# Last part of the down projection: eight final halves taken token tile by token tile, separate split buffers for the last four, and a reordered output tail

A Trainium2 kernel in raw Bass, reviewed for correctness before it was run.

## The reference

~~~python
import math
import jax, jax.numpy as jnp
from jax import lax
import numpy as np
D_MODEL = 2048
BATCH = 1
SEQ = 256
DEPTH = 1
CHUNK = 64
EPS = 1e-6
SSM_EXPAND = 2
D_INNER = SSM_EXPAND * D_MODEL
SSM_HEAD_DIM = 64
SSM_HEADS = D_INNER // SSM_HEAD_DIM
SSM_GROUPS = 8
SSM_HPG = SSM_HEADS // SSM_GROUPS
SSM_STATE = 128
SSM_CONV = 4
CONV_DIM = D_INNER + 2 * SSM_GROUPS * SSM_STATE
ATTN_HEAD_DIM = 128
ATTN_Q_HEADS = 16
ATTN_KV_HEADS = 4
ATTN_QPK = ATTN_Q_HEADS // ATTN_KV_HEADS
ATTN_SCALE = ATTN_HEAD_DIM ** -0.5
IDX_HEADS = 16
IDX_HEAD_DIM = 64
IDX_SCALE = (IDX_HEAD_DIM ** -0.5) * (IDX_HEADS ** -0.5)
TOPK_MAX = 256
Q_BLOCK = 128
N_BRANCHES = 2
D_FF = 2 * D_MODEL
FFN_CONV = 3
IN_SPLITS = (D_INNER, CONV_DIM, SSM_HEADS,
             ATTN_Q_HEADS * ATTN_HEAD_DIM, ATTN_KV_HEADS * ATTN_HEAD_DIM, ATTN_KV_HEADS * ATTN_HEAD_DIM,
             IDX_HEADS * IDX_HEAD_DIM, IDX_HEAD_DIM, IDX_HEADS,
             N_BRANCHES * D_MODEL)
D_IN_PROJ = sum(IN_SPLITS)
kernel_name = "hybrid_ssd_dsa_gated_sandwich"
def rmsnorm(x, g):
    x32 = x.astype(jnp.float32)
    y = x32 * lax.rsqrt(jnp.mean(x32 * x32, axis=-1, keepdims=True) + EPS)
    return (y * g.astype(jnp.float32)).astype(x.dtype)
def causal_dwconv(x, w, b):
    k = w.shape[0]
    length = x.shape[1]
    xp = jnp.pad(x, ((0, 0), (k - 1, 0), (0, 0)))
    y = b
    for i in range(k):
        y = y + xp[:, i:i + length] * w[i]
    return y
def split_in_proj(proj):
    offsets = [int(o) for o in np.cumsum(IN_SPLITS)[:-1]]
    return jnp.split(proj, offsets, axis=-1)
def ssd_chunked(x, dt, a, bm, cm):
    b, s = x.shape[:2]
    c = s // CHUNK
    x = x.reshape(b, c, CHUNK, SSM_GROUPS, SSM_HPG, SSM_HEAD_DIM)
    dt = dt.reshape(b, c, CHUNK, SSM_GROUPS, SSM_HPG)
    bm = bm.reshape(b, c, CHUNK, SSM_GROUPS, SSM_STATE)
    cm = cm.reshape(b, c, CHUNK, SSM_GROUPS, SSM_STATE)
    a_dt = dt * a
    xdt = x * dt[..., None]
    a_cs = jnp.cumsum(a_dt, axis=2)
    cs = jnp.moveaxis(a_cs, 2, -1)
    tri = jnp.tril(jnp.ones((CHUNK, CHUNK), dtype=bool))
    decay = jnp.exp(jnp.where(tri, cs[..., :, None] - cs[..., None, :], -jnp.inf))
    cb = jnp.einsum('bclgn,bcsgn->bcgls', cm, bm)
    y_diag = jnp.einsum('bcgls,bcgrls,bcsgrp->bclgrp', cb, decay, xdt)
    decay_to_end = jnp.exp(a_cs[:, :, -1:] - a_cs)
    states = jnp.einsum('bcsgn,bcsgr,bcsgrp->bcgrpn', bm, decay_to_end, xdt)
    chunk_decay = jnp.exp(a_cs[:, :, -1])
    def step(h, inp):
        st, dec = inp
        return h * dec[..., None, None] + st, h
    h0 = jnp.zeros((b, SSM_GROUPS, SSM_HPG, SSM_HEAD_DIM, SSM_STATE), dtype=states.dtype)
    _, h_in = lax.scan(step, h0, (jnp.moveaxis(states, 1, 0), jnp.moveaxis(chunk_decay, 1, 0)))
    h_in = jnp.moveaxis(h_in, 0, 1)
    y_off = jnp.einsum('bclgn,bcgrpn,bclgr->bclgrp', cm, h_in, jnp.exp(a_cs))
    return (y_diag + y_off).reshape(b, s, SSM_GROUPS, SSM_HPG, SSM_HEAD_DIM)
def ssd_mixer(z, xbc, dt_raw, conv_w, conv_b, dt_bias, a_log, d_skip, norm_g):
    b, s, _ = z.shape
    f32 = jnp.float32
    xbc = jax.nn.silu(causal_dwconv(xbc, conv_w, conv_b))
    xs, bm, cm = jnp.split(xbc, [D_INNER, D_INNER + SSM_GROUPS * SSM_STATE], axis=-1)
    xs = xs.reshape(b, s, SSM_GROUPS, SSM_HPG, SSM_HEAD_DIM).astype(f32)
    bm = bm.reshape(b, s, SSM_GROUPS, SSM_STATE).astype(f32)
    cm = cm.reshape(b, s, SSM_GROUPS, SSM_STATE).astype(f32)
    dt = jax.nn.softplus(dt_raw.astype(f32) + dt_bias.astype(f32)).reshape(b, s, SSM_GROUPS, SSM_HPG)
    a = -jnp.exp(a_log.astype(f32)).reshape(SSM_GROUPS, SSM_HPG)
    y = ssd_chunked(xs, dt, a, bm, cm)
    y = y + d_skip.astype(f32).reshape(SSM_GROUPS, SSM_HPG)[:, :, None] * xs
    y = y.reshape(b, s, D_INNER) * jax.nn.silu(z.astype(f32))
    yg = y.reshape(b, s, SSM_GROUPS, D_INNER // SSM_GROUPS)
    yg = yg * lax.rsqrt(jnp.mean(yg * yg, axis=-1, keepdims=True) + EPS)
    y = yg.reshape(b, s, D_INNER) * norm_g.astype(f32)
    return y.astype(z.dtype)
def dsa_mixer(q, k, v, q_idx, k_idx, w_idx):
    b, s, _ = q.shape
    f32 = jnp.float32
    top_k = min(TOPK_MAX, s // 4)
    nb = s // Q_BLOCK
    q = q.reshape(b, nb, Q_BLOCK, ATTN_KV_HEADS, ATTN_QPK, ATTN_HEAD_DIM)
    k = k.reshape(b, s, ATTN_KV_HEADS, ATTN_HEAD_DIM)
    v = v.reshape(b, s, ATTN_KV_HEADS, ATTN_HEAD_DIM)
    q_idx = q_idx.reshape(b, nb, Q_BLOCK, IDX_HEADS, IDX_HEAD_DIM)
    w_idx = w_idx.reshape(b, nb, Q_BLOCK, IDX_HEADS)
    k_idx32 = k_idx.astype(f32)
    key_pos = jnp.arange(s)
    def block(args):
        blk, qb, qib, wib = args
        qpos = blk * Q_BLOCK + jnp.arange(Q_BLOCK)
        limit = (qpos // CHUNK + 1) * CHUNK
        admissible = key_pos[None, :] < limit[:, None]
        rel = jax.nn.relu(jnp.einsum('bqhd,bkd->bqhk', qib.astype(f32), k_idx32))
        score = jnp.einsum('bqhk,bqh->bqk', rel, wib.astype(f32)) * IDX_SCALE
        score = jnp.where(admissible[None], score, -jnp.inf)
        top_val, top_idx = lax.top_k(score, top_k)
        valid = jnp.isfinite(top_val)
        kg = jax.vmap(lambda kb, ib: kb[ib])(k, top_idx)
        vg = jax.vmap(lambda vb, ib: vb[ib])(v, top_idx)
        logits = jnp.einsum('bqhgd,bqkhd->bqhgk', qb, kg).astype(f32) * ATTN_SCALE
        logits = jnp.where(valid[:, :, None, None, :], logits, -jnp.inf)
        p = jax.nn.softmax(logits, axis=-1).astype(vg.dtype)
        out = jnp.einsum('bqhgk,bqkhd->bqhgd', p, vg)
        return out.reshape(b, Q_BLOCK, ATTN_Q_HEADS * ATTN_HEAD_DIM)
    xs = (jnp.arange(nb), jnp.moveaxis(q, 1, 0), jnp.moveaxis(q_idx, 1, 0), jnp.moveaxis(w_idx, 1, 0))
    out = lax.map(block, xs)
    return jnp.moveaxis(out, 0, 1).reshape(b, s, ATTN_Q_HEADS * ATTN_HEAD_DIM)
def conv_ffn(h, w_up, conv_w, conv_b, w_down):
    u = causal_dwconv(h @ w_up, conv_w, conv_b)
    g, val = jnp.split(u, 2, axis=-1)
    return (jax.nn.gelu(g, approximate=True) * val) @ w_down
def setup_inputs(seed: int = 0) -> dict:
    key = jax.random.key(seed)
    ks = jax.random.split(key, 24)
    f32 = jnp.float32
    nrm = lambda k, shape, fan_in: jax.random.normal(k, shape, f32) * (fan_in ** -0.5)
    gain = lambda k: 1.0 + 0.02 * jax.random.normal(k, (DEPTH, D_MODEL), f32)
    dt0 = jnp.exp(jax.random.uniform(ks[9], (DEPTH, SSM_HEADS), f32) * (math.log(0.1) - math.log(0.001)) + math.log(0.001))
    dt_bias = dt0 + jnp.log(-jnp.expm1(-dt0))
    a_log = jnp.log(jax.random.uniform(ks[10], (DEPTH, SSM_HEADS), f32, 1.0, 16.0))
    return {
        "x": jax.random.normal(ks[0], (BATCH, SEQ, D_MODEL), f32),
        "norm_mix_pre": gain(ks[1]),
        "norm_mix_post": gain(ks[2]),
        "norm_ffn_pre": gain(ks[3]),
        "norm_ffn_post": gain(ks[4]),
        "w_in": nrm(ks[5], (DEPTH, D_MODEL, D_IN_PROJ), D_MODEL),
        "b_gate": 0.01 * jax.random.normal(ks[6], (DEPTH, N_BRANCHES * D_MODEL), f32),
        "conv_xbc_w": nrm(ks[7], (DEPTH, SSM_CONV, CONV_DIM), SSM_CONV),
        "conv_xbc_b": 0.01 * jax.random.normal(ks[8], (DEPTH, CONV_DIM), f32),
        "dt_bias": dt_bias,
        "a_log": a_log,
        "d_skip": 1.0 + 0.02 * jax.random.normal(ks[11], (DEPTH, SSM_HEADS), f32),
        "ssm_norm": 1.0 + 0.02 * jax.random.normal(ks[12], (DEPTH, D_INNER), f32),
        "w_ssm_out": nrm(ks[13], (DEPTH, D_INNER, D_MODEL), D_INNER),
        "w_attn_out": nrm(ks[14], (DEPTH, ATTN_Q_HEADS * ATTN_HEAD_DIM, D_MODEL), ATTN_Q_HEADS * ATTN_HEAD_DIM),
        "w_mix_out": nrm(ks[15], (DEPTH, D_MODEL, D_MODEL), D_MODEL),
        "w_up": nrm(ks[16], (DEPTH, D_MODEL, 2 * D_FF), D_MODEL),
        "conv_ffn_w": nrm(ks[17], (DEPTH, FFN_CONV, 2 * D_FF), FFN_CONV),
        "conv_ffn_b": 0.01 * jax.random.normal(ks[18], (DEPTH, 2 * D_FF), f32),
        "w_down": nrm(ks[19], (DEPTH, D_FF, D_MODEL), D_FF),
    }
def reference(x, norm_mix_pre, norm_mix_post, norm_ffn_pre, norm_ffn_post, w_in, b_gate,
              conv_xbc_w, conv_xbc_b, dt_bias, a_log, d_skip, ssm_norm, w_ssm_out, w_attn_out,
              w_mix_out, w_up, conv_ffn_w, conv_ffn_b, w_down):
    for l in range(DEPTH):
        h = rmsnorm(x, norm_mix_pre[l])
        proj = h @ w_in[l]
        z, xbc, dt_raw, q, k, v, q_idx, k_idx, w_idx, gate_logits = split_in_proj(proj)
        y_ssm = ssd_mixer(z, xbc, dt_raw, conv_xbc_w[l], conv_xbc_b[l], dt_bias[l], a_log[l],
                          d_skip[l], ssm_norm[l]) @ w_ssm_out[l]
        y_attn = dsa_mixer(q, k, v, q_idx, k_idx, w_idx) @ w_attn_out[l]
        g_ssm, g_attn = jnp.split(jax.nn.sigmoid(gate_logits + b_gate[l]), N_BRANCHES, axis=-1)
        merged = g_ssm * y_ssm + g_attn * y_attn
        x = x + rmsnorm(merged @ w_mix_out[l], norm_mix_post[l])
        h = rmsnorm(x, norm_ffn_pre[l])
        x = x + rmsnorm(conv_ffn(h, w_up[l], conv_ffn_w[l], conv_ffn_b[l], w_down[l]), norm_ffn_post[l])
    return x
_drawn_inputs = setup_inputs
def setup_inputs(seed=0):
    import zlib
    import numpy as np
    out = dict(_drawn_inputs(seed))
    spreads = {}
    factors = {'norm_mix_post': 3.354,
     'norm_ffn_pre': 3.55,
     'norm_ffn_post': 4.975,
     'b_gate': 8.0,
     'conv_xbc_b': 5.074,
     'd_skip': 5.215,
     'ssm_norm': 3.513,
     'conv_ffn_b': 7.095}
    for name, (base, spread) in spreads.items():
        noise = np.random.default_rng([zlib.crc32(name.encode()), seed]).standard_normal(out[name].shape)
        drawn = base * np.exp(spread * noise) if base else spread * noise
        out[name] = __import__('jax').numpy.asarray(drawn.astype(out[name].dtype))
    for name, factor in factors.items():
        out[name] = (out[name] * factor).astype(out[name].dtype)
    return out
~~~

## The kernel before

This version passed the check below.

Parts that the change does not touch are left out, as marked.

~~~python
from contextlib import ExitStack
import concourse.bass as bass
from concourse import mybir
F32 = mybir.dt.float32
F32R = mybir.dt.float32r
BF16 = mybir.dt.bfloat16
ALU = mybir.AluOpType
ACT = mybir.ActivationFunctionType
AXIS = mybir.AxisListType
P = 128
T = 256
D = 2048
KT = D // P
D_INNER, D_FF = 4096, 4096
GROUPS, HPG, HEAD, STATE = 8, 8, 64, 128
HEADS = GROUPS * HPG
GX = D_INNER // GROUPS // P
QH, KVH = 16, 4
IDXH = 16
TOPK = 64
EPS = 1e-6
ATTN_SCALE = float(P) ** -0.5
IDX_SCALE = (64.0 ** -0.5) * (16.0 ** -0.5)
NONE = -1e30
TAKEN = -3e38
# ... lines 26 to 36 left out
PAR = {}
# ... lines 38 to 42 left out
PAR_ROWS = _at
PAR["skip"] = 5 * P
PAR_COLS = 5 * P + 32
HALF, TILE = {}, {}
_h = _t = 0
for _name, _halves, _tiles in (("Q", 136, 32), ("S", 320, 80), ("G", 128, 16), ("O", 192, 16), ("M", 64, 8),
                               ("U", 256, 64), ("D", 128, 8)):
    HALF[_name], TILE[_name] = _h, _t
    _h += _halves
    _t += _tiles
HALVES = _h
V_HALVES, V_TILES = 16, 3
UNCOPIED = V_TILES + 32
IDX_BANK = (5, 6, 7, 4)
LEAD = 3
LOADS = 2
MISC_Q = 1 + IDXH
MISC_S = 9
MISC_G = MISC_Q + GROUPS * MISC_S
BOTH_LOGITS, BOTH_PROBS, VALUES_CB = 1, 6, 13
PAR_LOADS = 11
X_CHUNK = 512
X_PIECES = ((0, 256), (256, 512), (512, 1024), (1024, 1536), (1536, 2048))
X_PIECE_OF = {0: 0, 2: 1, 4: 2, 8: 3, 12: 4}
X_SQUARES = {5: 0, 7: 1, 9: 2, 11: 3}
NORMED = {(3, 2): 0, (3, 3): 1, (4, 5): 2, (4, 6): 3, (5, 5): 4, (5, 6): 5, (6, 5): 6, (6, 6): 7}
DECAYS = (20, 22, 24, 26, 28, 30, 32, 34)
HEAD_WEIGHTS = (21, 23, 25, 27, 31, 33, 34, 36)
Y_TILES = (31, 32, 38, 39)
WIDE = 512
V_WIDE = WIDE + IDXH
KD_BANK = 5
H2_TURNS = [range(6)] + [(2 * j + 4, 2 * j + 5) for j in range(1, 6)] + [(), ()]
class Links:
    def __init__(self, eng, sem):
        self.eng, self.sem, self.n, self.shift, self.per = eng, sem, 0, 0, 0
    def link(self, ins):
        ins.then_inc(self.sem, 1)
        self.n += 1
        return self.n
    def linked(self, mark=None):
        self.eng.wait_ge(self.sem, (self.n if mark is None else mark) + self.shift)
    def enter(self, i, first, per):
        self.start, self.per, self.shift = self.n, per, (i - first) * per
    def leave(self, turns):
        assert self.n - self.start == self.per, (self.n - self.start, self.per)
        self.n, self.shift = self.start + self.per * turns, 0
def build(nc, x, norm_mix_pre, norm_mix_post, norm_ffn_pre, norm_ffn_post, w_in, b_gate, conv_xbc_w,
          conv_xbc_b, dt_bias, a_log, d_skip, ssm_norm, w_ssm_out, w_attn_out, w_mix_out, w_up,
          conv_ffn_w, conv_ffn_b, w_down, out):
    ctx = ExitStack()
    with ctx:
        def sem(name):
            return ctx.enter_context(nc.semaphore(name))
        ARENA = 207 * 1024 + 512
        base = (nc.sbuf_base + 63) // 64 * 64
        ctx.enter_context(nc.sbuf_tensor("arena", [P, ARENA // 4], F32))
        K = 1024
        def place(name, shape, dt, at):
# ... lines 102 to 104 left out
            at = (at + 31) // 32 * 32
            assert at + size <= ARENA, name
            return nc.alloc_sbuf_tensor_at(name, shape, dt, offset=base + at), at + size
        RH, RY, RO, RG = 0, 32 * K, 96 * K, 128 * K
        RR = 160 * K
# ... lines 110 to 124 left out
        prob_hi, prob_lo_at = place("prob_hi", [P, 2, 3 * P], F32R, at)
        prob_lo, prob_end = place("prob_lo", [P, 2, 3 * P], F32R, prob_lo_at)
        rms, at = place("rms", [P, T], F32, at)
        rstd, at = place("rstd", [P, T], F32, at)
        yn, at = place("yn", [P, 2, T], F32, at)
        sum_hi, at = place("sum_hi", [P, T], F32R, at)
        sum_lo, at = place("sum_lo", [P, T], F32R, at)
        assert prob_end <= at
        h_s, _ = place("h_s", [P, KT, 2 * T], F32R, RH)
        v_hi, at = place("v_hi", [P, 4, V_WIDE], F32R, RH)
        v_lo, at = place("v_lo", [P, 4, V_WIDE], F32R, at)
        idx_raw, at = place("idx_raw", [P, KT, IDXH], F32, at)
        assert at <= RY
        y_s, _ = place("y_s", [P, 32, 2 * T], F32R, RY)
        y_raw, _ = place("y_raw", [P, 32, T], F32, RY + 32 * K)
        o_s, _ = place("o_s", [P, KT, 2 * T], F32R, RO)
        q_t, _ = place("q_t", [P, KT, T], F32, RY + 48 * K)
        out_t, _ = place("out_t", [P, 2, D], F32, RO)
        gate, _ = place("gate", [P, 2, 2 * D], F32, RG)
        gained, _ = place("gained", [P, 2, D], F32, RG)
        x2, _ = place("x2", [P, 2, D], F32, RG + 16 * K)
        junk, at = place("junk", [P, 2, 2 * WIDE], F32, RY)
        mix_rows, at = place("mix_rows", [KT, P], F32, at)
        par_rows, at = place("par_rows", [P, 6, P], F32, at)
        skip2, at = place("skip2", [32, 2], F32, at)
        diag1, at = place("diag1", [P, 2, P], F32, at)
        assert at <= RY + 20 * K
        x_rows, at = place("x_rows", [P, 2, D], F32, RY + 32 * K)
        x_again, at = place("x_again", [P, 2, D], F32, RY)
        mix_gain, at = place("mix_gain", [P, D], F32, at)
        mix_junk, at = place("mix_junk", [P, WIDE], F32, at)
        diag2, _ = place("diag2", [P, 2, P], F32, at)
        ffn_gain, at = place("ffn_gain", [P, D], F32, RH + 16 * K)
        ffn_junk, _ = place("ffn_junk", [P, WIDE], F32, at)
        k_idx, at = place("k_idx", [P, T], F32, RY + 48 * K)
        dt_w, at = place("dt_w", [P, T], F32, at)
        dtv, at = place("dtv", [64, 9, T], F32, at)
        cs, at = place("cs", [64, T], F32, at)
        assert at <= RY + 64 * K
        small, at = place("small", [64, 4], F32, RY + 20 * K)
        q_idx, at = place("q_idx", [P, 2, 2, T], F32, at)
        rel, at = place("rel", [P, 2, 3 * P], F32, at)
        assert at <= RY + 32 * K
        k_t, at = place("k_t", [P, KVH, T], F32, RG)
        v_tok, at = place("v_tok", [P, KVH, T], F32, at)
        cs_rows, at = place("cs_rows", [P, HPG, 3 * P], F32, at)
# ... lines 171 to 200 left out
        bank = [ctx.enter_context(nc.psum_tensor(f"bank{b}", [P, 512], F32)) for b in range(8)]
# ... lines 202 to 253 left out
        def _(sp):
# ... lines 255 to 265 left out
            def slot_free(u):
                sp.wait_ge(lo_done, 2 * u - 6)
            def plain(w, m, c, u, s):
                if not isinstance(u, int) or u >= 4:
# ... lines 270 to 273 left out
            def two(w, m, g, u, s):
                slot_free(u)
                for k in range(2):
                    src = w[:, 4 * m:4 * m + 4, k, bass.ds(g, 1), :].rearrange("p t g c -> p t (g c)")
                    sp.dma_start(raw[:, s, :, P * k:P * k + P], src).then_inc(raw_in[s], 16)
            def wide(w, m, c, u, s):
                if not isinstance(u, int) or u >= 4:
# ... lines 281 to 344 left out
        def _(pool):
# ... lines 346 to 369 left out
            for name, a in rows.items():
                src = rows_of(a)
                r0, n = PAR[name], src.shape[0]
                for b in range(r0 // P, (r0 + n - 1) // P + 1):
                    lo, hi = max(r0, b * P), min(r0 + n, b * P + P)
                    pool.dma_start(par_rows[lo - b * P:hi - b * P, b, :], src[lo - r0:hi - r0, :]).then_inc(par_in, 16)
                    loads += 1
            assert loads == PAR_LOADS, loads
            pool.wait_ge(tile_out, V_TILES + 1)
            pool.dma_start(k_idx[0:64, :], dt_w[64:P, :]).then_inc(k_copied, 16)
            cs_dram = nc.dram_tensor("cs_dram", (HEADS, T), F32, kind="Internal").ap()
# ... lines 381 to 387 left out
            def stage_attention(i):
# ... lines 389 to 396 left out
                linked()
                pool.tensor_tensor(v_low[:], v_st[:], v_high[:].bitcast(F32), ALU.subtract).then_inc(staged_attn, 1)
            def stage_ssd(i):
                for s in range(2):
# ... lines 401 to 430 left out
            for n in range(4):
                s, rows = n // 2, slice(64 * (n % 2), 64 * (n % 2) + 64)
                pool.wait_ge(half_used, HALF["M"] - 16 + 6 * n)
                pool.dma_start(x_again[rows, s, :], x_view[rows, s, :]).then_inc(x_again_in, 16)
            pool.wait_ge(half_used, HALF["M"] + 6)
            pool.dma_start(mix_gain[:], norm_mix_post.rearrange("a d -> (a d)").partition_broadcast(P)).then_inc(gain_in[0], 16)
            pool.wait_ge(half_used, HALF["U"])
            pool.dma_start(ffn_gain[:], norm_ffn_post.rearrange("a d -> (a d)").partition_broadcast(P)).then_inc(gain_in[1], 16)
            pool.wait_ge(x_again_in, 64)
# ... lines 440 to 452 left out
                    for t in range(2):
                        pool.wait_ge(tile_out, i * 4 + (TILE["U"] + 2 * k + t + 1))
                        u = fpad[:, k, t, 2:2 + T]
                        pool.tensor_tensor(u, u, rstd[:], ALU.mult).then_inc(u_scaled, 1)
        @block.scalar
        def _(act):
            links = Links(act, act_link)
            link, linked = links.link, links.linked
            act.dma_start(mix_rows[:], rows_of(norm_mix_pre)).then_inc(mix_in, 16)
            act.dma_start(idx_raw[:, 0:4, :], w_in.rearrange("a (t p) c -> p (a t) c", p=P)[:, 0:4, KI0 + 64:KI0 + 64 + IDXH]).then_inc(
                idx_in[0], 16)
            def split(i, per, c):
                slot, m = (c // 2) % 4, c % 2
                first = isinstance(i, int) and isinstance(c, int) and i == 0 and c < 2
                if first and c == 0:
                    act.wait_ge(raw_first, 16)
                elif m == 0 or first:
                    act.wait_ge(raw_in[slot], i * (LOADS * 2 * per) + 16 * (LOADS * (c // 8 + 1) - (1 if slot == 0 else 0)))
                if not isinstance(i, int) or i * per + c >= 4:
                    act.wait_ge(half_used, i * per + (c - 3))
                if isinstance(i, int) and c < V_HALVES:
                    act.activation(v_hi[:, c % 4, 0:WIDE], raw[:, slot, 2 * m:2 * m + 2, :].rearrange("p k c -> p (k c)"), ACT.Copy)
                    if c % 4 == 0:
                        act.wait_ge(idx_in[c // 4], 16)
                    act.activation(v_hi[:, c % 4, WIDE:V_WIDE], idx_raw[:, c, :], ACT.Copy).then_inc(hi_done, 1)
                elif isinstance(i, int) and c < V_HALVES + 8:
                    act.activation(w_hi[:, c % 4, :, 0:P], raw[:, slot, 2 * m:2 * m + 2, 0:P], ACT.Copy).then_inc(hi_done, 1)
                else:
                    act.activation(w_hi[:, c % 4, :, :], raw[:, slot, 2 * m:2 * m + 2, :], ACT.Copy).then_inc(hi_done, 1)
            def main_copy(i, halves, tiles, h, n, b):
                act.wait_ge(half_used, i * halves + (h + 1))
                if not isinstance(i, int) or i * tiles + n >= 2:
                    act.wait_ge(tile_out, i * tiles + (n - 1))
                act.activation(tmp[:, n % 2, :], bank[b][:, 0:T], ACT.Copy).then_inc(main_out, 1)
            def h_hi_of(kt):
                act.wait_ge(h_mm, kt + 1)
                act.activation(o_s[:, kt, 0:T], bank[4 + kt % 4][:, 0:T], ACT.Copy,
                               scale=col("mix_pre", kt)).then_inc(h_hi, 1)
            act.wait_ge(consts, 1)
            act.activation(eps[:, 2:3], eps[:, 0:1], ACT.Sqrt)
            act.wait_ge(mix_mm, 1)
            act.activation(par[:, 0:KT], bank[0][:, 0:KT], ACT.Copy).then_inc(mix_out, 1)
            act.wait_ge(mix_out, 1)
            for kt in range(4):
# ... lines 497 to 507 left out
            def normed_hi_of(kt):
                act.wait_ge(normed, kt + 1)
                act.activation(h_s[:, kt, 0:T], yn[:, kt % 2, :], ACT.Copy).then_inc(normed_hi, 1)
            for j in range(V_HALVES):
                split(0, 0, j + LEAD)
# ... lines 513 to 520 left out
            for p in range(1, 8):
                for j in range(8):
                    split(0, 0, 8 * p + 8 + j + LEAD)
                    if (p, j) == (1, 3):
                        act.wait_ge(row_mm, 1)
                        act.activation(rstd[:], bank[4][:, 0:T], ACT.Copy).then_inc(row_out, 1)
                    if (p, j) in NORMED:
                        normed_hi_of(NORMED[p, j])
# ... lines 529 to 545 left out
                    if (p, j) == (7, 7):
                        act.wait_ge(par_mm, 1)
                        act.activation(par[:, KT:4 * P], bank[6][:, KT:4 * P], ACT.Copy)
                        act.activation(par[:, 4 * P:PAR_ROWS], bank[7][:, 0:PAR_ROWS - 4 * P], ACT.Copy)
                        act.activation(par[:, 5 * P:PAR_COLS], bank[7][:, P:P + 32], ACT.Copy).then_inc(par_out, 1)
                if p == 1:
                    main_copy(0, 0, 0, 8 * p + 15, V_TILES, KD_BANK)
# ... lines 553 to 555 left out
            with act.Fori(0, 4) as i:
                for j in range(16):
                    split(i, 16, 72 + j + LEAD)
                    if j % 8 == 1:
                        act.wait_ge(normed, i * 2 + (8 + j // 8 + 1))
                        act.activation(h_s[:, bass.ds(i * 2 + (8 + j // 8), 1), 0:T].rearrange("p a t -> p (a t)"),
                                       yn[:, j // 8, :], ACT.Copy).then_inc(normed_hi, 1)
                    if j % 8 == 7:
                        for t in range(2):
                            k = j // 8
                            main_copy(i, 16, 4, 72 + j, 16 + 2 * k + t, 2 * k + t)
            H, N = HALF["S"], TILE["S"]
# ... lines 568 to 572 left out
            def attention_pt(i, a):
                act.wait_ge(misc_ready, i * MISC_S + (MISC_Q + 3 + a))
                act.activation(prob_hi[:, a, :], of_head[a][:, 0:3 * P], ACT.Copy).then_inc(pt_done, 1)
            def attention_hi(i, a):
                act.wait_ge(misc_ready, i * MISC_S + (MISC_Q + 5 + a))
                n = i * 2 + a
                dst = o_s[:, n, 0:T] if isinstance(n, int) else o_s[:, bass.ds(n, 1), 0:T].rearrange("p a t -> p (a t)")
                act.activation(dst, misc[:, T * a:T * a + T], ACT.Copy).then_inc(o_hi, 1)
            def first_tap(i, k, tile):
                for t in range(2):
# ... lines 583 to 603 left out
            with act.Fori(0, GROUPS) as i:
                for j in range(40):
# ... lines 606 to 618 left out
                    if j == 15:
                        act.wait_ge(misc_ready, i * MISC_S + (MISC_Q + 7))
                        act.activation(cb[:], cb_ps[:, 0:3 * P], ACT.Copy).then_inc(cb_done, 1)
                    if j == 16:
                        first_tap(i, 1, (i * 4, i * 4 + 1))
# ... lines 624 to 638 left out
            H, N = HALF["G"], TILE["G"]
            with act.Fori(0, GROUPS) as i:
                for j in range(16):
# ... lines 642 to 648 left out
                    if j == 5:
                        act.wait_ge(sq_added, i * 3 + 3)
                        act.activation(sum_hi[:], sq_sum[:], ACT.Copy).then_inc(sum_hi_done, 1)
                    if j == 8:
                        act.wait_ge(misc_ready, i + (MISC_G + 1))
                        act.activation(rms[:], misc[:, 0:T], ACT.Sqrt, scale=1.0 / 512,
                                       bias=eps[:, 0:1]).then_inc(misc_read, 1)
                    if 11 <= j < 15:
                        act.wait_ge(yn_done, i * 4 + (j - 10))
                        dst = y_s[:, bass.ds(i * 4 + (j - 11), 1), 0:T].rearrange("p a t -> p (a t)")
                        act.activation(dst, yn[:, (j + 1) % 2, :], ACT.Copy).then_inc(yn_hi, 1)
            H, N = HALF["O"], TILE["O"]
            def merged_hi(c):
                for n in range(4):
                    kt = c * 4 + n
                    act.wait_ge(m_mm, c * 4 + (n + 1))
                    dst = h_s[:, kt, 0:T] if isinstance(c, int) else (
                        h_s[:, bass.ds(kt, 1), 0:T].rearrange("p a t -> p (a t)"))
                    act.activation(dst, bank[4 + n][:, 0:T], ACT.Copy, scale=0.5).then_inc(m_hi, 1)
            def branch_turn(i, before):
                for j in range(48):
# ... lines 670 to 680 left out
            H, N = HALF["M"], TILE["M"]
            def wide_sq(i, per, h, n, k, use, junk, roots=False):
                for t in range(2):
                    q = i * 4 + (2 * k + t)
                    if t == 0:
                        act.wait_ge(front_done, i * 2 + (2 * (use // 2) * 2 + k + 1))
                    else:
                        act.wait_ge(half_used, i * per + (h + 1))
                    act.wait_ge(main_out, i * 4 + (n - UNCOPIED + 2 * k + t))
                    dst = stat[:, use, q:q + 1] if isinstance(q, int) else stat[:, use, bass.ds(q, 1)]
# ... lines 691 to 733 left out
            H, N = HALF["U"], TILE["U"]
# ... lines 735 to 742 left out
            def ffn_hi(f):
                act.wait_ge(f_act, f + 1)
                dst = y_s[:, f, 0:T] if isinstance(f, int) else y_s[:, bass.ds(f, 1), 0:T].rearrange("p a t -> p (a t)")
                act.activation(dst, fa[:], ACT.Copy).then_inc(f_hi, 1)
            def ffn_turn(i, turn):
                for k in range(2):
                    f = i * 2 + (k - 1)
                    for j in range(8):
# ... lines 751 to 759 left out
                        elif turn == 1 and k == 0:
                            if j == 0:
                                act.wait_ge(rb_mm, 1)
                                act.activation(rstd[:], bank[4][:, 0:T], ACT.Copy).then_inc(rb_out, 1)
                            if j == 1:
                                ffn_first(0, 0)
# ... lines 766 to 787 left out
            H, N = HALF["D"], TILE["D"]
            def down_turn(i, last):
                for k in range(2):
                    for j in range(32):
                        if not last or 32 * k + j + LEAD < 64:
                            split(i, 64, H + 32 * k + j + LEAD)
                        if not last and k == 0:
                            if j == 2:
                                ffn_first(31, 1)
                            if j == 4:
                                ffn_gelu(31)
                            if j == 6:
                                ffn_hi(31)
                                load_root()
                    wide_sq(i, 64, H + 32 * k + 31, N, k, 2, ffn_junk, last and k == 1)
            with act.Fori(0, 1) as i:
                down_turn(i, False)
            down_turn(1, True)
        @block.vector
        def _(dve):
            links = Links(dve, dve_link)
            link, linked = links.link, links.linked
            def lo(i, per, c):
                dve.wait_ge(hi_done, i * per + (c + 1))
                of_raw = raw[:, (c // 2) % 4, 2 * (c % 2):2 * (c % 2) + 2, :]
                if isinstance(i, int) and c < V_HALVES:
                    dve.tensor_tensor(v_lo[:, c % 4, 0:WIDE], of_raw.rearrange("p k c -> p (k c)"),
                                      v_hi[:, c % 4, 0:WIDE].bitcast(F32), ALU.subtract)
                    dve.tensor_tensor(v_lo[:, c % 4, WIDE:V_WIDE], idx_raw[:, c, :], v_hi[:, c % 4, WIDE:V_WIDE].bitcast(F32),
                                      ALU.subtract).then_inc(lo_done, 1)
                elif isinstance(i, int) and c < V_HALVES + 8:
                    dve.tensor_tensor(w_lo[:, c % 4, :, 0:P], of_raw[:, :, 0:P], w_hi[:, c % 4, :, 0:P].bitcast(F32),
                                      ALU.subtract).then_inc(lo_done, 1)
                else:
                    dve.tensor_tensor(w_lo[:, c % 4, :, :], of_raw, w_hi[:, c % 4, :, :].bitcast(F32),
                                      ALU.subtract).then_inc(lo_done, 1)
            def evac(i, per, n, b, dst, skip=V_TILES):
                dve.wait_ge(main_out, i * per + (n - skip + 1))
                dve.tensor_tensor(dst, bank[b][:, T:2 * T], tmp[:, n % 2, :], ALU.add).then_inc(tile_out, 1)
            def h_lo_of(kt):
                dve.wait_ge(h_hi, kt + 1)
                dve.scalar_tensor_tensor(out=o_s[:, kt, T:2 * T], in0=bank[4 + kt % 4][:, 0:T], scalar=col("mix_pre", kt),
                                         in1=o_s[:, kt, 0:T].bitcast(F32), op0=ALU.mult, op1=ALU.subtract).then_inc(h_split, 1)
            def x_square(q):
                dve.wait_ge(x_in[q + 1], 16)
# ... lines 833 to 839 left out
            def raw_h(kt, c):
                return (o_s[:, kt, c:c + T] if isinstance(kt, int) else
                        o_s[:, bass.ds(kt, 1), c:c + T].rearrange("p a t -> p (a t)")).bitcast(F32)
            def normed_sum(kt, y):
# ... lines 844 to 847 left out
            def normed_lo_of(kt, y):
                part = (lambda c: h_s[:, kt, c:c + T]) if isinstance(kt, int) else (
                    lambda c: h_s[:, bass.ds(kt, 1), c:c + T].rearrange("p a t -> p (a t)"))
                dve.wait_ge(normed_hi, kt + 1)
                dve.tensor_tensor(part(T), yn[:, y, :], part(0).bitcast(F32), ALU.subtract).then_inc(normed_split, 1)
            def evac_normed(i, per, n, b, dsts):
                marks = []
                for t in range(2):
                    dve.wait_ge(main_out, i * per + (n + t - V_TILES + 1))
                    marks.append(link(dve.tensor_tensor(dsts[t], bank[b + t][:, T:2 * T], tmp[:, (n + t) % 2, :], ALU.add)))
                for t in range(2):
# ... lines 859 to 901 left out
            for t in range(2):
                dve.tensor_scalar(diag1[:, t, :], ident[:], stat[:, 0, 10 + t:11 + t], None, ALU.mult).then_inc(diag1_done, 1)
            dve.wait_ge(half_used, V_HALVES)
            for t in range(2):
                root = stat[:, 0, 10 + t:11 + t]
# ... lines 907 to 999 left out
            H, N = HALF["S"], TILE["S"]
# ... lines 1001 to 1015 left out
            def attention_lo(i, a):
# ... lines 1017 to 1019 left out
                dve.wait_ge(o_hi, i * 2 + (a + 1))
                dve.tensor_tensor(part(T), misc[:, T * a:T * a + T], part(0).bitcast(F32), ALU.subtract).then_inc(o_read, 1)
            def probs_lo(i, a):
                dve.wait_ge(pt_done, i * 2 + (a + 1))
                dve.tensor_tensor(prob_lo[:, a, :], of_head[a][:, 0:3 * P], prob_hi[:, a, :].bitcast(F32),
                                  ALU.subtract).then_inc(pt_split, 1)
            def conv_taps(i, k, tile):
                mark = [0, 0]
# ... lines 1028 to 1126 left out
            H, N = HALF["G"], TILE["G"]
# ... lines 1128 to 1136 left out
            with dve.Fori(0, GROUPS // 2) as i:
                links.enter(i, 0, 2)
                for k in range(2):
                    for j in range(16):
                        lo(i, 32, H + 16 * k + j + LEAD)
                        if j == 6:
                            dve.wait_ge(sum_hi_done, i * 2 + (k + 1))
                            dve.tensor_tensor(sum_lo[:], sq_sum[:], sum_hi[:].bitcast(F32), ALU.subtract).then_inc(sum_split, 1)
                        if j == 9:
                            dve.wait_ge(misc_read, i * 2 + (MISC_Q + k + 1))
# ... lines 1147 to 1153 left out
                        if 11 <= j < 15:
                            n = 4 * k + j - 11
                            dve.wait_ge(yn_hi, i * 8 + (n + 1))
                            part = lambda c: y_s[:, bass.ds(i * 8 + n, 1), c:c + T].rearrange("p a t -> p (a t)")
                            dve.tensor_tensor(part(T), yn[:, (j + 1) % 2, :], part(0).bitcast(F32), ALU.subtract).then_inc(y_split, 1)
                    gate_out(i, k)
            links.leave(GROUPS // 2)
            H, N = HALF["O"], TILE["O"]
# ... lines 1162 to 1173 left out
            def merged_lo(c):
                for n in range(4):
# ... lines 1176 to 1179 left out
                    dve.scalar_tensor_tensor(out=part(T), in0=bank[4 + n][:, 0:T], scalar=0.5, in1=part(0).bitcast(F32),
                                             op0=ALU.mult, op1=ALU.subtract).then_inc(m_split, 1)
            def branch_turn(i, before):
                for j in range(48):
# ... lines 1184 to 1192 left out
            H, N = HALF["M"], TILE["M"]
            def wide_gain(i, per, n, b, gain, k, between=None):
                for t in range(2):
                    if t and between is not None:
                        between()
                    dve.wait_ge(main_out, i * per + (n - UNCOPIED + t + 1))
                    at = i * (2 * WIDE) + WIDE * k
                    dve.tensor_tensor(gained[:, t, bass.ds(at, WIDE)], bank[b + t][:], gain[:, bass.ds(at, WIDE)],
# ... lines 1201 to 1235 left out
            def h2_lo_of(kt):
                dve.wait_ge(h2_hi, kt + 1)
                dve.scalar_tensor_tensor(out=o_s[:, kt, T:2 * T], in0=bank[4 + kt % 4][:, 0:T], scalar=col("ffn_pre", kt),
                                         in1=o_s[:, kt, 0:T].bitcast(F32), op0=ALU.mult, op1=ALU.subtract).then_inc(h2_split, 1)
            link(dve.memset(fpad[:, :, :, 0:2], 0.0))
            H, N = HALF["U"], TILE["U"]
# ... lines 1242 to 1260 left out
            def ffn_lo(f):
                part = (lambda c: y_s[:, f, c:c + T]) if isinstance(f, int) else (
                    lambda c: y_s[:, bass.ds(f, 1), c:c + T].rearrange("p a t -> p (a t)"))
                dve.wait_ge(f_hi, f + 1)
                dve.tensor_tensor(part(T), fa[:], part(0).bitcast(F32), ALU.subtract).then_inc(act_split, 1)
            def ffn_turn(i, turn):
                for k in range(2):
# ... lines 1268 to 1313 left out
            H, N = HALF["D"], TILE["D"]
            def down_turn(i, last):
                for k in range(2):
                    for j in range(32):
                        if not last or 32 * k + j + LEAD < 64:
                            lo(i, 64, H + 32 * k + j + LEAD)
                        if not last and k == 0:
# ... lines 1321 to 1324 left out
                            if j == 7:
                                ffn_lo(31)
                    if not last or k == 0:
                        wide_gain(i, 4, N + 2 * k, 2 * k, ffn_gain, k)
            dve.wait_ge(gain_in[1], 16)
# ... lines 1330 to 1334 left out
                dve.tensor_reduce(stat[:, 2, 8 + t:9 + t], stat[:, 2, t:8:2], AXIS.X, ALU.add).then_inc(summed, 1)
            def last_gain(t):
                dve.tensor_tensor(gained[:, t, 3 * WIDE:D], bank[2 + t][:], ffn_gain[:, 3 * WIDE:D],
                                  ALU.mult).then_inc(tile_out, 1)
            def inverse_of(t):
                dve.wait_ge(rooted, 3 + t)
                dve.reciprocal(stat[:, 2, 12 + t:13 + t], stat[:, 2, 10 + t:11 + t]).then_inc(inverted, 1)
                dve.wait_ge(inverted, 3 + t)
            def output(t, q):
                at = slice(WIDE * q, WIDE * q + WIDE)
                if q == 3:
                    dve.wait_ge(tile_out, N + 7 + t)
                dve.scalar_tensor_tensor(out=out_t[:, t, at], in0=gained[:, t, at], scalar=stat[:, 2, 12 + t:13 + t],
                                         in1=x2[:, t, at], op0=ALU.mult, op1=ALU.add).then_inc(out_done, 1)
            total_of(0)
            last_gain(0)
            dve.wait_ge(tile_out, N + 6)
            inverse_of(0)
            for q in range(3):
                output(0, q)
            total_of(1)
            last_gain(1)
            output(0, 3)
            inverse_of(1)
            for q in range(4):
                output(1, q)
        @block.tensor
        def _(pe):
            def half_of_one(c, src, k0, b, start):
                pe.wait_ge(lo_done, c + 1)
                for k in range(2):
                    pe.matmul(bank[b][:], w_hi[:, c % 4, k, 0:P], src[:, k0 + k, :],
                              start=start and k == 0, stop=False, skip_group_check=True)
                for k in range(2):
                    last = pe.matmul(bank[b][:, T:2 * T], w_lo[:, c % 4, k, 0:P], src[:, k0 + k, 0:T],
                                     start=False, stop=True, skip_group_check=True)
                last.then_inc(half_used, 1)
            def v_part(c, w, at, t):
                for k, (c0, c1) in enumerate(((0, T), (T, V_WIDE))):
                    last = pe.matmul(bank[2 * t + k][:, 0:c1 - c0], o_s[:, c, at + P * t:at + P * t + P], w[:, c % 4, c0:c1],
                                     start=c == 0 and w is v_hi and at == 0, stop=True, skip_group_check=True)
                return last
            def v_half(c):
                pe.wait_ge(lo_done, c + 1)
                for t in range(2):
                    for w, at in ((v_hi, 0), (v_lo, 0), (v_hi, T)):
                        last = v_part(c, w, at, t)
                last.then_inc(half_used, 1)
            def half(i, per, c, src, k0, b0, b1, start):
                pe.wait_ge(lo_done, i * per + (c + 1))
                for t, b in enumerate((b0, b1)):
                    for k in range(2):
                        pe.matmul(bank[b][:], w_hi[:, c % 4, k, P * t:P * t + P], src[:, k0 + k, :],
                                  start=start and k == 0, stop=False, skip_group_check=True)
                    for k in range(2):
                        last = pe.matmul(bank[b][:, T:2 * T], w_lo[:, c % 4, k, P * t:P * t + P], src[:, k0 + k, 0:T],
                                         start=False, stop=True, skip_group_check=True)
                last.then_inc(half_used, 1)
            def wide_part(c, src, kt, b, t):
                hi = w_hi[:, c % 4, :, :].rearrange("p k c -> p (k c)")
                low = w_lo[:, c % 4, :, :].rearrange("p k c -> p (k c)")
                for w, at in ((hi, 0), (low, 0), (hi, T)):
                    last = pe.matmul(bank[b + t][:], src[:, kt, at + P * t:at + P * t + P], w,
                                     start=kt == 0 and w is hi and at == 0, stop=True, skip_group_check=True)
                return last
            def wide_halves_by_t(i, per, c, src, kt, b, n):
                for m in range(n):
                    pe.wait_ge(lo_done, i * per + (c + m + 1))
                    last = wide_part(c + m, src, kt + m, b, 0)
                last.then_inc(front_done, 1)
                for m in range(n):
                    wide_part(c + m, src, kt + m, b, 1).then_inc(half_used, 1)
            def wide_half(i, per, c, src, kt, b, front=None):
                pe.wait_ge(lo_done, i * per + (c + 1))
                for t in range(2):
                    last = wide_part(c, src, kt, b, t)
                    if t == 0 and kt == front:
                        last.then_inc(front_done, 1)
                last.then_inc(half_used, 1)
            def first_half():
                pe.wait_ge(hi_done, 1)
                pe.wait_ge(h_hi, 1)
                for t in range(2):
                    v_part(0, v_hi, 0, t)
                pe.wait_ge(h_split, 1)
                for t in range(2):
                    v_part(0, v_hi, T, t)
                pe.wait_ge(lo_done, 1)
                for t in range(2):
                    last = v_part(0, v_lo, 0, t)
# ... lines 1425 to 1499 left out
            H, N = HALF["S"], TILE["S"]
# ... lines 1501 to 1571 left out
            H, N = HALF["G"], TILE["G"]
# ... lines 1573 to 1582 left out
            H, N = HALF["O"], TILE["O"]
# ... lines 1584 to 1602 left out
            H, N = HALF["M"], TILE["M"]
# ... lines 1604 to 1635 left out
            H, N = HALF["U"], TILE["U"]
# ... lines 1637 to 1639 left out
                    for j in range(8):
                        if first and k == 0:
                            pe.wait_ge(h2_split, 2 * j + 2)
                        half(i, 16, H + 8 * k + j, o_s, 2 * j, 2 * k, 2 * k + 1, j == 0)
                        if first and k == 0 and j < 6:
                            for kt in (2 * j + 4, 2 * j + 5):
                                h2_bank(kt)
            up_turn(0, True)
            pe.wait_ge(diag2_done, 4)
            for t in range(2):
                last = mm(bank[4][:, P * t:P * t + P], ones[:], diag2[:, t, :], t == 0)
            last.then_inc(rb_mm, 1)
            with pe.Fori(1, 16) as i:
                up_turn(i, False)
            H, N = HALF["D"], TILE["D"]
            def down_turn(i, last):
                for k in range(2):
                    pe.wait_ge(tile_out, i * 4 + (N + 2 * k - 2))
                    for j in range(28 if last and k else 32):
                        if j % 2 == 0:
                            pe.wait_ge(act_split, j + 2)
                        wide_half(i, 64, H + 32 * k + j, y_s, j, 2 * k, 31)
                    if last and k:
                        pe.wait_ge(act_split, 32)
                        wide_halves_by_t(i, 64, H + 32 * k + 28, y_s, 28, 2 * k, 4)
            with pe.Fori(0, 1) as i:
                down_turn(i, False)
            down_turn(1, True)
_INS = ["x", "norm_mix_pre", "norm_mix_post", "norm_ffn_pre", "norm_ffn_post", "w_in", "b_gate", "conv_xbc_w",
        "conv_xbc_b", "dt_bias", "a_log", "d_skip", "ssm_norm", "w_ssm_out", "w_attn_out", "w_mix_out", "w_up",
        "conv_ffn_w", "conv_ffn_b", "w_down"]
def kernel(**inputs):
    import numpy as np
    import concourse.bacc as bacc
    from concourse.bass_utils import run_bass_kernel_spmd
    nc = bacc.Bacc("TRN2", target_bir_lowering=False, num_devices=1)
    arrays, args = {}, []
    for name in _INS:
        a = np.ascontiguousarray(inputs[name])
        arrays[f"in_{name}"] = a
        args.append(nc.dram_tensor(f"in_{name}", a.shape, mybir.dt.from_np(a.dtype), kind="ExternalInput").ap())
    args.append(nc.dram_tensor("out", (1, T, D), F32, kind="ExternalOutput").ap())
    build(nc, *args)
# ... lines 1683 to 1685 left out
~~~

## The change

The kernel's tail is shortened by finishing the first token tile's columns of the last w_down chunk earlier, so that its squares, gain and output overlap the second token tile's matmuls. `BY_T` raises the halves taken tile by tile from 4 to 8. The last four halves get their own hi and lo buffers, `last_hi` and `last_lo`, in the dead upper half of `o_s`, because the ring of four `w_hi`/`w_lo` slots is not released until the second pass. The vector engine then writes all four output pieces of token tile 0 before it turns to tile 1.

~~~diff
--- before.py
+++ after.py
@@ -71,8 +71,9 @@
 Y_TILES = (31, 32, 38, 39)
 WIDE = 512
 V_WIDE = WIDE + IDXH
 KD_BANK = 5
+BY_T, LAST_SPLITS = 8, HALF["D"] + 64 - 4
 H2_TURNS = [range(6)] + [(2 * j + 4, 2 * j + 5) for j in range(1, 6)] + [(), ()]
 class Links:
     def __init__(self, eng, sem):
         self.eng, self.sem, self.n, self.shift, self.per = eng, sem, 0, 0, 0
@@ -139,8 +140,11 @@
         y_raw, _ = place("y_raw", [P, 32, T], F32, RY + 32 * K)
         o_s, _ = place("o_s", [P, KT, 2 * T], F32R, RO)
         q_t, _ = place("q_t", [P, KT, T], F32, RY + 48 * K)
         out_t, _ = place("out_t", [P, 2, D], F32, RO)
+        last_hi, at = place("last_hi", [P, 4, WIDE], F32R, RO + 16 * K)
+        last_lo, at = place("last_lo", [P, 4, WIDE], F32R, at)
+        assert at <= RG
         gate, _ = place("gate", [P, 2, 2 * D], F32, RG)
         gained, _ = place("gained", [P, 2, D], F32, RG)
         x2, _ = place("x2", [P, 2, D], F32, RG + 16 * K)
         junk, at = place("junk", [P, 2, 2 * WIDE], F32, RY)
@@ -467,11 +471,15 @@
                 if first and c == 0:
                     act.wait_ge(raw_first, 16)
                 elif m == 0 or first:
                     act.wait_ge(raw_in[slot], i * (LOADS * 2 * per) + 16 * (LOADS * (c // 8 + 1) - (1 if slot == 0 else 0)))
-                if not isinstance(i, int) or i * per + c >= 4:
+                last = isinstance(i, int) and i == 1 and c >= LAST_SPLITS
+                if not last and (not isinstance(i, int) or i * per + c >= 4):
                     act.wait_ge(half_used, i * per + (c - 3))
-                if isinstance(i, int) and c < V_HALVES:
+                if last:
+                    act.activation(last_hi[:, c % 4, :], raw[:, slot, 2 * m:2 * m + 2, :].rearrange("p k c -> p (k c)"),
+                                   ACT.Copy).then_inc(hi_done, 1)
+                elif isinstance(i, int) and c < V_HALVES:
                     act.activation(v_hi[:, c % 4, 0:WIDE], raw[:, slot, 2 * m:2 * m + 2, :].rearrange("p k c -> p (k c)"), ACT.Copy)
                     if c % 4 == 0:
                         act.wait_ge(idx_in[c // 4], 16)
                     act.activation(v_hi[:, c % 4, WIDE:V_WIDE], idx_raw[:, c, :], ACT.Copy).then_inc(hi_done, 1)
@@ -809,9 +817,12 @@
             link, linked = links.link, links.linked
             def lo(i, per, c):
                 dve.wait_ge(hi_done, i * per + (c + 1))
                 of_raw = raw[:, (c // 2) % 4, 2 * (c % 2):2 * (c % 2) + 2, :]
-                if isinstance(i, int) and c < V_HALVES:
+                if isinstance(i, int) and i == 1 and c >= LAST_SPLITS:
+                    dve.tensor_tensor(last_lo[:, c % 4, :], of_raw.rearrange("p k c -> p (k c)"),
+                                      last_hi[:, c % 4, :].bitcast(F32), ALU.subtract).then_inc(lo_done, 1)
+                elif isinstance(i, int) and c < V_HALVES:
                     dve.tensor_tensor(v_lo[:, c % 4, 0:WIDE], of_raw.rearrange("p k c -> p (k c)"),
                                       v_hi[:, c % 4, 0:WIDE].bitcast(F32), ALU.subtract)
                     dve.tensor_tensor(v_lo[:, c % 4, WIDE:V_WIDE], idx_raw[:, c, :], v_hi[:, c % 4, WIDE:V_WIDE].bitcast(F32),
                                       ALU.subtract).then_inc(lo_done, 1)
@@ -1349,13 +1360,12 @@
             total_of(0)
             last_gain(0)
             dve.wait_ge(tile_out, N + 6)
             inverse_of(0)
-            for q in range(3):
+            for q in range(4):
                 output(0, q)
             total_of(1)
             last_gain(1)
-            output(0, 3)
             inverse_of(1)
             for q in range(4):
                 output(1, q)
         @block.tensor
@@ -1390,10 +1400,13 @@
                         last = pe.matmul(bank[b][:, T:2 * T], w_lo[:, c % 4, k, P * t:P * t + P], src[:, k0 + k, 0:T],
                                          start=False, stop=True, skip_group_check=True)
                 last.then_inc(half_used, 1)
             def wide_part(c, src, kt, b, t):
-                hi = w_hi[:, c % 4, :, :].rearrange("p k c -> p (k c)")
-                low = w_lo[:, c % 4, :, :].rearrange("p k c -> p (k c)")
+                if c >= LAST_SPLITS:
+                    hi, low = last_hi[:, c % 4, :], last_lo[:, c % 4, :]
+                else:
+                    hi = w_hi[:, c % 4, :, :].rearrange("p k c -> p (k c)")
+                    low = w_lo[:, c % 4, :, :].rearrange("p k c -> p (k c)")
                 for w, at in ((hi, 0), (low, 0), (hi, T)):
                     last = pe.matmul(bank[b + t][:], src[:, kt, at + P * t:at + P * t + P], w,
                                      start=kt == 0 and w is hi and at == 0, stop=True, skip_group_check=True)
                 return last
@@ -1654,15 +1667,15 @@
             H, N = HALF["D"], TILE["D"]
             def down_turn(i, last):
                 for k in range(2):
                     pe.wait_ge(tile_out, i * 4 + (N + 2 * k - 2))
-                    for j in range(28 if last and k else 32):
+                    for j in range(32 - BY_T if last and k else 32):
                         if j % 2 == 0:
                             pe.wait_ge(act_split, j + 2)
                         wide_half(i, 64, H + 32 * k + j, y_s, j, 2 * k, 31)
                     if last and k:
                         pe.wait_ge(act_split, 32)
-                        wide_halves_by_t(i, 64, H + 32 * k + 28, y_s, 28, 2 * k, 4)
+                        wide_halves_by_t(i, 64, H + 32 * k + 32 - BY_T, y_s, 32 - BY_T, 2 * k, BY_T)
             with pe.Fori(0, 1) as i:
                 down_turn(i, False)
             down_turn(1, True)
 _INS = ["x", "norm_mix_pre", "norm_mix_post", "norm_ffn_pre", "norm_ffn_post", "w_in", "b_gate", "conv_xbc_w",
~~~

## The check

The check is the build for the chip, then a run in the instruction-level simulator with its race detector on. The run must end, and the outputs must be finite and agree with the reference within bounds. The ways it can end:

A. it passes
B. a data race: two accesses to the same memory (SBUF, PSUM or DRAM) that nothing orders, a PSUM bank conflict among them
C. a semaphore race: a wait that different increments can meet, or an increment or clear that is not ordered with a wait and can change what the wait sees
D. deadlock or hang: instructions wait on each other for ever, whether the build finds the cycle, the simulator stops, or the run times out
E. NaN or inf turns up in an output or on the way
F. wrong values: finite, but they differ from the reference by more than the check allows
G. a read of memory that was never written or still holds another tile's data, or an access out of bounds
H. the build refuses the kernel: no space, an operand or instruction that the hardware rules do not allow, or a check of the builder such as low-precision accumulation
I. the chip stops the program with an error

## The review, before the run

**Numbers.** `HALF["D"]` is 136+320+128+192+64+256 = 1096, so `LAST_SPLITS` is 1156. The D phase has two turns of 64 halves. On PE each turn uses c = 1096..1159, and there the turn enters only through `i * per`. So c = 1156..1159 occurs in both turns.

**Which buffer each engine picks (least trust).**
- ACT uses `last = isinstance(i, int) and i == 1 and c >= LAST_SPLITS`, and DVE's `lo` has the same test. Both therefore switch only in `down_turn(1, True)`.
- PE's `wide_part(c, src, kt, b, t)` receives no `i` and tests only `if c >= LAST_SPLITS`.
- In `with pe.Fori(0, 1) as i: down_turn(i, False)`, k = 1 and j = 28..31 give c = 1156..1159. PE therefore multiplies by `last_hi`/`last_lo`.
- In that turn ACT and DVE put these four splits into `w_hi`/`w_lo`, since `i` is not the integer 1. No matmul reads them there, and nothing has yet written `last_*`.

**What turn 0 reads.** `last_hi` lies at RO+16K, which is `o_s` rows 8..11, and `last_lo` is rows 12..15. Those bytes were written in full with h2 (hi in 0:T, lo in T:2T), so they are finite and not NaN.

Output columns 512..1023 lose the w_down rows of kt 28..31 and gain products with h2. In columns 512..767 the moving values are h2 highs, of size about 12, against about 1/64 for w_down. That is some 800 times too large over 512 of the 4096 terms, taken from both `last_hi` and `last_lo`. The final rmsnorm sums squares over the whole row, so the other columns are scaled down too. The post gain of about 5 leaves this plainly visible.

**Would another detector fire first?**
- h2 writes to `o_s` against the stray reads: PE has waited on `h2_split` for these tiles during U, so they are ordered.
- Stray reads against turn 1's writes: ACT's split of c = 1155 waits for half_used ≥ 64 + 1152, far beyond turn 0's end at 1160. DVE follows through `hi_done`. No race.
- Tensors here are raw overlapping allocations, so reading through an alias should not be refused as a stale tile. A small chance remains.

**Turn 1 as intended: safe.**
- Splits 1152..1155 wait for halves through 1151. Those are the `wide_half` trips j = 0..23, which do increment `half_used`.
- Splits 1156..1159 skip the wait and use separate slots, so the t = 0 pass of eight cannot deadlock.
- `raw_in` is still awaited on even c, and slot release through `lo_done` keeps its count.
- `front_done` gets one increment from `wide_halves_by_t`, in place of the kt = 31 one. `half_used` gets eight in the t = 1 pass.
- U's PE reads of `o_s` end before ACT writes `last_hi`, by the same `half_used` chain.

**Placement.** 16K + 8K + 8K ends exactly at RG, so the assert holds. `out_t` covers only RO..RO+16K. The [P, 512] F32R moving operand is within the matmul limit that the Trainium skill gives under "TensorE: Matmul & The Clock Gate". The output dtype on both split engines is F32R.

**DVE tail.** After `wide_gain` for k = 0, `tile_out` reaches N+6. `last_gain(0)` makes it N+7, which is what `output(0, 3)` waits for. The order of `out_done` increments is unchanged, and tile 1 still waits for N+8. `output(0, 3)` touches no PSUM bank.

**Numerics otherwise.** The order of the three hi/lo products per half is unchanged. The start flag still falls on kt = 0, in `wide_half`.

The remaining suspicion is not closed by any line. PE's selection lacks the turn condition that its two producers have.

A 3%, B 4%, C 1%, D 1%, E 2%, F 82%, G 5%, H 1%, I 1%

Forecast: F.

## The result

The version read memory that it had not written, or went out of bounds.

~~~text
RuntimeError: Attempt to read data for sbuf tensor last_hi_80 (id: 38) accessed memory that's potentially conflicting with
  - o_s_77 (line 108, 
~~~

## The repair

A later version passed the same check. Against the failing version:

~~~diff
--- before.py
+++ after.py
@@ -1394,35 +1394,35 @@
                 pe.wait_ge(lo_done, i * per + (c + 1))
                 for t, b in enumerate((b0, b1)):
                     for k in range(2):
                         pe.matmul(bank[b][:], w_hi[:, c % 4, k, P * t:P * t + P], src[:, k0 + k, :],
                                   start=start and k == 0, stop=False, skip_group_check=True)
                     for k in range(2):
                         last = pe.matmul(bank[b][:, T:2 * T], w_lo[:, c % 4, k, P * t:P * t + P], src[:, k0 + k, 0:T],
                                          start=False, stop=True, skip_group_check=True)
                 last.then_inc(half_used, 1)
-            def wide_part(c, src, kt, b, t):
-                if c >= LAST_SPLITS:
+            def wide_part(c, src, kt, b, t, last=False):
+                if last:
                     hi, low = last_hi[:, c % 4, :], last_lo[:, c % 4, :]
                 else:
                     hi = w_hi[:, c % 4, :, :].rearrange("p k c -> p (k c)")
                     low = w_lo[:, c % 4, :, :].rearrange("p k c -> p (k c)")
                 for w, at in ((hi, 0), (low, 0), (hi, T)):
                     last = pe.matmul(bank[b + t][:], src[:, kt, at + P * t:at + P * t + P], w,
                                      start=kt == 0 and w is hi and at == 0, stop=True, skip_group_check=True)
                 return last
             def wide_halves_by_t(i, per, c, src, kt, b, n):
                 for m in range(n):
                     pe.wait_ge(lo_done, i * per + (c + m + 1))
-                    last = wide_part(c + m, src, kt + m, b, 0)
+                    last = wide_part(c + m, src, kt + m, b, 0, c + m >= LAST_SPLITS)
                 last.then_inc(front_done, 1)
                 for m in range(n):
-                    wide_part(c + m, src, kt + m, b, 1).then_inc(half_used, 1)
+                    wide_part(c + m, src, kt + m, b, 1, c + m >= LAST_SPLITS).then_inc(half_used, 1)
             def wide_half(i, per, c, src, kt, b, front=None):
                 pe.wait_ge(lo_done, i * per + (c + 1))
                 for t in range(2):
                     last = wide_part(c, src, kt, b, t)
                     if t == 0 and kt == front:
                         last.then_inc(front_done, 1)
                 last.then_inc(half_used, 1)
             def first_half():
                 pe.wait_ge(hi_done, 1)
~~~

## Which parts matter

Each of these was run through the same check:

- only the part of the repair at lines 1403 to 1404 (from `def wide_part(c, src, kt, b, t):`) of the failing version: gave wrong values ("output 0 (1, 256, 2048): relative error 1.988e-01 (under 2e-2 is asked for); farthest at (0, 230, 2041): 5.50422477722168 for -5.730998992919922")

## Why

**The fault.** Three engines must agree on which buffer holds a half, and they do not decide by the same condition. ACT's `split` uses `last_hi` under `last = isinstance(i, int) and i == 1 and c >= LAST_SPLITS`. DVE's `lo` tests the same three things. PE's `wide_part(c, src, kt, b, t)` is not given `i` and tests only `if c >= LAST_SPLITS:`.

**The numbers.** `HALF["D"]` is 136 + 320 + 128 + 192 + 64 + 256 = 1096, so `LAST_SPLITS` is 1156. On PE every turn of the D phase names its halves 1096..1159; there the turn appears only in `i * per`. ACT and DVE run `LEAD` halves ahead, but they too name 1156..1159 in each turn. Halves 1156..1159 therefore come up in both turns.

**How the message comes about.**
- In the first turn, inside `with pe.Fori(0, 1) as i:`, `wide_half` reaches c = 1156..1159 at k = 1, j = 28..31. PE then takes `last_hi[:, c % 4, :]` and `last_lo[:, c % 4, :]` as moving operands.
- ACT and DVE put those splits into `w_hi` and `w_lo`. They write `last_*` only in `down_turn(1, True)`.
- `last_hi` starts at RO + 16K. An `o_s` row is 2 KiB, so `last_hi` covers `o_s` rows 8..11 and `last_lo` rows 12..15. Those bytes were last written as `o_s`, the split h2.

The simulator refuses a read through `last_hi` of bytes that belong to `o_s`, which is what the message says. The printed text does not name the reading engine. The only other reader of `last_hi` is DVE's `lo`, which waits on `hi_done` after ACT's write.

**The repair.**
- `wide_part` gets `last=False` and tests `if last:`. `wide_half` does not pass the flag, so the first turn goes back to `w_hi`/`w_lo`, where its splits are. This removes the refused read.
- `wide_halves_by_t` passes `c + m >= LAST_SPLITS`. In the D phase it is called only under `if last and k:`, and the halves of earlier phases lie below 1156, so the flag is true only in the second turn, for the last four of its eight halves.

Together these make PE's choice equal to that of its producers. This cures the fault; it does not merely silence the check.

**The part that was run alone.** With only the two lines of `wide_part` changed, the run gave finite wrong values, relative error 1.988e-01. The refused read no longer stopped it, but nothing passed the flag.

In the second turn PE then read `w_hi`/`w_lo` for 1156..1159, while ACT and DVE had written those splits to `last_*`. Since c % 4 is 0..3 for both groups, the slots still held 1152..1155. Input rows 28..31 were thus multiplied by the weights of rows 24..27, in columns 1536..2047. The farthest error, at column 2041, lies there. Both pieces are needed.

The two call-site changes alone were not run; by the code they would pass a sixth argument that the old `wide_part` does not accept.

**Not at fault.** `BY_T`, the placement of `last_hi` and `last_lo`, the skipped `half_used` wait and the new order of `output(0, 3)` are untouched by the repair, and the repaired version passed.

**Not settled.** The values the failing version would have produced without the refusal are not shown by any run.

## On a chip

Yes: in the first turn TensorE would multiply by the h2 bytes of `o_s` rows 8..15 in place of four w_down halves, so columns 512..1023 would be wrong, and the row-wide post norm would spread the error to the other columns, with no error raised. This rests on the code's placement and on the Trainium skill's "SBUF — State Buffer", by which an operand is a start address with steps and counts, so nothing in it carries a tensor's name; no chip run is shown.

## The review in hindsight

The review named the cause exactly: PE's `if c >= LAST_SPLITS` lacks the turn condition that ACT and DVE have, so the first turn reads `last_*` before anything is written there. It then chose F, and the result was G.

The step that went wrong is "Tensors here are raw overlapping allocations, so reading through an alias should not be refused as a stale tile." That was assumed, not checked. The check lists a read of memory that "still holds another tile's data" as a failure of its own. `place` gives `last_hi` its own name and address through `alloc_sbuf_tensor_at`, on bytes that `o_s` wrote last.

The review's own sentence "nothing has yet written `last_*`" already described that failure. Because the bytes are finite, it went on to compute the wrong output, but a refused read stops the run before any output is compared.

## What to carry to other kernels

When a buffer is split off for the last trips of a loop, write out the condition by which each engine selects it and compare them over every turn; an index that repeats each turn cannot tell turns apart. A helper that cannot work out the choice from its arguments needs the deciding flag passed in, and every caller that needs it must pass it: changing the helper alone turned this refused read into wrong values. When a buffer is laid over an older tensor, reading it as a matmul's moving operand before its first write under the new name is refused by the simulator even if the bytes are finite, so that failure comes before the outputs are compared.
